# A change to a kernel

A Trainium2 kernel in raw Bass. Each change is traced through the code before it is run; then its result is given, and at the end why.

## The inputs

From the reference program:

~~~python
D_MODEL = 1024
BATCH = 1
SEQ = 512
DEPTH = 1
HEAD_DIM = 64
A_HEADS = 6
A_BRANCHES = ((128, 1), (512, 4), (2048, 16))
B_HEADS = 4
B_KEY_DIM = 32
B_VAL_DIM = 64
B_GATE_RANK = 16
B_GATE_TAU = 16.0
B_CHUNK = 16
C_HEADS = 6
C_BLOCK = 256
C_TOPK = 3
C_QCHUNK = 16
REL_BUCKETS = 32
REL_MAX_DIST = 2048
D_FF = 4 * D_MODEL
EPS = 1e-6
NEG_INF = -1e30
A_WIDTH = A_HEADS * HEAD_DIM
B_QK = B_HEADS * B_KEY_DIM
B_WIDTH = B_HEADS * B_VAL_DIM
C_WIDTH = C_HEADS * HEAD_DIM
MIX_WIDTH = A_WIDTH + B_WIDTH + C_WIDTH
IN_SIZES = (A_WIDTH, A_WIDTH, A_WIDTH, B_QK, B_QK, B_WIDTH, B_WIDTH, B_GATE_RANK, C_WIDTH, C_WIDTH, C_WIDTH)
IN_WIDTH = sum(IN_SIZES)
DEPTH_2 = 2
CTX_LEN = 256
GRID_W = 64
FOURIER_GROUPS = 4
FOURIER_GD = 64
FOURIER_W = FOURIER_GROUPS * FOURIER_GD
ATT_HEADS = 8
ATT_KV_HEADS = 2
ATT_GROUP = ATT_HEADS // ATT_KV_HEADS
ATT_W = ATT_HEADS * HEAD_DIM
ATT_KV_W = ATT_KV_HEADS * HEAD_DIM
HG_HEADS = 4
HG_DK = 64
HG_DV = 64
HG_W = HG_HEADS * HG_DK
def setup_inputs(seed=0):
    out = dict(first_inputs(seed))
    for name, value in second_inputs(seed + 1).items():
        if name != "x":
            out[name + "_2"] = value
    return out
def setup_inputs(seed=0):
    import zlib
    import numpy as np
    out = dict(_drawn_inputs(seed))
    spreads = {}
    factors = {'norm1_w': 2.951,
     'gla_b_a': 3.081,
     'gla_norm_w': 6.65,
     'q_norm_2': 8.0,
     'k_norm_2': 8.0,
     'hg_norm_2': 7.691,
     'final_norm_2': 2.707}
    for name, (base, spread) in spreads.items():
        noise = np.random.default_rng([zlib.crc32(name.encode()), seed]).standard_normal(out[name].shape)
        drawn = base * np.exp(spread * noise) if base else spread * noise
        out[name] = __import__('jax').numpy.asarray(drawn.astype(out[name].dtype))
    for name, factor in factors.items():
        out[name] = (out[name] * factor).astype(out[name].dtype)
    return out
~~~

## The kernel

This version passes the check below. Parts that the changes do not touch are left out, as marked.

~~~python
import math
from contextlib import ExitStack
import numpy as np
import concourse.bass as bass
from concourse import mybir
F32 = mybir.dt.float32
F32R = mybir.dt.float32r
I32 = mybir.dt.int32
ALU = mybir.AluOpType
ACT = mybir.ActivationFunctionType
AX = mybir.AxisListType
P = 128
D = 1024
KT = D // P
SEQ = 512
CTX = 256
TOK = SEQ + CTX
# ... lines 18 to 21 left out
PW = 256
# ... lines 23 to 30 left out
LAYERS = 2
STRIP = 640
Z_FLOOR = -43.0
EXP_CAP = 85.0
SUB = 16
CH = 32
# ... lines 37 to 43 stand in the diff
    phases = {}
    def t_panel(w, col, cols, writer, tile, parts, row=0, kt=KT):
        return (w, row, kt, col, cols, [("T", m, writer, tile + m, parts) for m in range(cols // P)])
    def tok_panel(w, col, cols, out, tiles):
        return (w, 0, KT, col, cols, [("tok", t, "tok", out, None) for t in tiles])
# ... lines 49 to 86 left out
    return phases
def panel_places():
    places, size = {}, {}
    for name, panels in w_panels().items():
# ... lines 91 to 100 stand in the diff
             for (w, row, c0), (at, kt, ncol) in panel_places().items() if w == name]
    return np.concatenate(parts)
def blocks_kernel(nc, dram, out_t):
    phases = w_panels()
    places = panel_places()
    def panel_src(w, row, c0):
        o, kt, ncol = places[w, row, c0]
        return dram[w][o:o + P * kt * ncol].rearrange("(p k n) -> p k n", p=P, k=kt)
# ... lines 109 to 127 stand in the diff
        fence = ctx.enter_context(nc.sbuf_tensor("fence", [P, (nc.sbuf_usable_end - base) // 4 - 32], F32))
        del fence
        def put(name, shape, dt=F32, offset=None):
            size = 4 * math.prod(shape[1:])
            if offset is None:
                offset = at[0]
# ... lines 134 to 136 left out
        class Signal:
            def __init__(self, handle, base=0, tally=None):
                self.sem, self.base, self.tally = handle, base, [0] if tally is None else tally
            def at(self, n):
                return self.base + n
            def up(self):
                self.tally[0] += 1
                return self.tally[0]
        def sem(name):
            return Signal(ctx.enter_context(nc.semaphore(name)))
        x, _ = put("x", [P, KT, SEQ])
        xc, xc_at = put("xc", [P, KT, CTX])
        raw, raw_at = put("raw", [P, 3, KT, PW])
        w_hi, w_at = put("w_hi", [P, 2, KT, PW], F32R)
        w_lo, _ = put("w_lo", [P, 2, KT, PW], F32R)
        a_hi, hi_at = put("a_hi", [P, KT, TOK], F32R)
        a_lo, lo_at = put("a_lo", [P, KT, TOK], F32R)
        proj, proj_at = put("proj", [P, 17, TOK])
        tok_at = proj_at + 15 * TOK * 4
        tok2 = nc.alloc_sbuf_tensor_at("tok2", [P, NT, 384], F32, offset=tok_at)
        at[0] = proj_at + 54 * 1024
# ... lines 158 to 161 left out
        cols, _ = put("cols", [P, NCOLS])
        ident, _ = put("ident", [P, P])
        ones, _ = put("ones", [P, P])
        head_mean, _ = put("head_mean", [P, P])
        ones_r, _ = put("ones_r", [P, P], F32R)
# ... lines 167 to 174 stand in the diff
        s_at = at[0]
        assert s_at + 15 * 1024 <= nc.sbuf_usable_end, (s_at, nc.sbuf_usable_end)
        def over(name, shape, offset, dt=F32):
            assert offset + 4 * math.prod(shape[1:]) <= nc.sbuf_usable_end
            return nc.alloc_sbuf_tensor_at(name, shape, dt, offset=offset)
        K = 1024
        sq = over("sq", [P, 2, TOK], s_at)
        tmp = over("tmp", [P, 2, TOK], s_at + 6 * K)
        rstd = over("rstd", [P, TOK], s_at + 12 * K)
        pt = over("pt", [P, 2, 2, SEQ], s_at)
# ... lines 185 to 193 stand in the diff
        final_sq = [over(f"final_sq{k}", [P, SEQ], lo_at + (5 + k) * TOK * 4) for k in range(2)]
        final_root = over("final_root", [P, SEQ], s_at)
        roots, both_scales, eps_sq = small[:, 128:136], small[:, 136:144], small[:, 144:145]
        turned_ident = over("turned_ident", [P, P], s_at + 14 * K)
# ... lines 198 to 244 left out
        r_tmp = over("r_tmp", [P, SEQ], tok_at)
        r_cos = over("r_cos", [P, SEQ], tok_at + 2 * K)
        r_sin = over("r_sin", [P, SEQ], tok_at + 4 * K)
        turn = over("turn", [P, P], tok_at + 6 * K)
# ... lines 249 to 254 stand in the diff
        s_load = sem("constants_loaded")
        s_raw = [sem(f"raw_loaded{i}") for i in range(3)]
        s_four_tables = [sem(f"fourier_tables_loaded{l}") for l in range(LAYERS)]
# ... lines 258 to 270 stand in the diff
        s_out = sem("output_stored")
        s_end = {e: sem(f"stage_end_{e}") for e in ("pe", "act", "dve")}
        a_step = sem("act_step")
        v_step = sem("dve_step")
# ... lines 275 to 281 left out
        def stage_end(eng, name):
            stage_of[name] += 1
            eng.drain().then_inc(s_end[name].sem, 1)
            eng.wait_ge(s_end["pe"].sem, stage_of[name])
            eng.wait_ge(s_end["act"].sem, stage_of[name])
            eng.wait_ge(s_end["dve"].sem, stage_of[name])
        jobs = []
        for name in order:
            for i in where[name]:
                if stream[i][0] == "ada":
                    continue
                w, row, kt, c0, ncol, js = stream[i]
                for j in js:
                    jobs.append((i, j))
        ACT_WRITES = ("proj", "tok")
        third_of_in2 = {where[f"in2_{l}"][2]: l for l in range(LAYERS)}
        s_rope_tables = [sem(f"rotary_tables_loaded{l}") for l in range(LAYERS)]
# ... lines 299 to 305 stand in the diff
            job_of.setdefault(i, []).append(n)
            if j[2] in ACT_WRITES:
                n_act += 1
                freed.append((s_fa, n_act))
# ... lines 310 to 316 stand in the diff
                n_dve += 1
                freed.append((s_fd, n_dve))
        slot_of, before_in = [], []
        sums_of, sums_after = {("norm", 0): PS[3], ("norm", 2): PS[0]}, {}
# ... lines 321 to 343 left out
        def span(parts):
            return slice(SEQ if "x" not in parts else 0, TOK if "c" in parts else SEQ)
        block = ctx.enter_context(nc.Block())
        @block.sync
        def _(sp):
            sp.dma_start(cols[:], dram["cols"]).then_inc(s_cols.sem, 16)
            for c in range(X_CHUNKS):
                sp.dma_start(x[:, 2 * c:2 * c + 2, :], dram["x"][:, 2 * c:2 * c + 2, :]).then_inc(s_x[c].sem, 16)
            for n, panel in enumerate(stream):
                if n == 1:
# ... lines 354 to 363 stand in the diff
                    l = after_scans[n] - 1
                    sp.wait_ge(s_end["pe"].sem, 3 + 2 * l)
                    for dst, src in ((f_feat[:], dram["f_feat"]), (w_four[:], dram[f"w_four_{l}"].rearrange("(h p) n -> p h n", p=P)),
                                     (f_tab[:], dram["f_tab"]), (f_tab_c[:], dram["f_tab_c"])):
                        sp.dma_start(dst, src).then_inc(s_four_tables[l].sem, 16)
                    sp.wait_ge(s_free.sem, s_free.at(after_scans[n]))
                if n >= 3:
                    if stream[n - 3][0] == "ada":
                        sp.wait_ge(s_ada.sem, ada_rank[n - 3] + 1)
                    else:
# ... lines 374 to 380 stand in the diff
                    src = panel_src(w, row, c0)
                    sp.dma_start(raw[:, n % 3, 0:kt, 0:ncol], src).then_inc(s_raw[n % 3].sem, 16)
        N_CONST = 7
# ... lines 384 to 412 left out
        def local(stage, name):
            kind, i = stage
            if (kind, name) not in stage_sems:
                stage_sems[kind, name] = sem(f"{kind}_{name}")
            shared = stage_sems[kind, name]
            return Signal(shared.sem, sum(int(made(kind, j, name)) for j in range(i)), shared.tally)
# ... lines 419 to 433 left out
        def norm_square(a, st, parts, k):
# ... lines 435 to 439 left out
            for n, (src, own, dst, c) in enumerate(parts_of(parts)):
                end = n == len(parts) - 1
                tell = sqd if end else a_step
# ... lines 443 to 463 left out
        def norm_act(a, st, parts, vec, then=None):
# ... lines 465 to 490 left out
        def norm_dve(v, st, parts, vec):
            scaled, high, low = (local(st, s) for s in ("scaled", "high", "low"))
            root = local(st, "root")
            turns = [(n, part, k) for n, part in enumerate(parts_of(parts)) for k in range(KT)]
            def lower(n, part, k):
                src, own, dst, c = part
# ... lines 497 to 499 left out
                nc.vector.scalar_tensor_tensor(a_lo[:, k, dst], tmp[:, k % 2, dst], vec(k, c)[1],
                                                    a_hi[:, k, dst].bitcast(F32), ALU.add, ALU.subtract).then_inc(low.sem, 1)
                v.wait_ge(low.sem, low.up())
            for m, (n, part, k) in enumerate(turns):
                src, own, dst, c = part
                v.wait_ge(root.sem, root.at(n + 1))
                nc.vector.scalar_tensor_tensor(tmp[:, k % 2, dst], src[:, k, own], vec(k, c)[0],
                                                    rstd[:, dst], ALU.mult, ALU.mult).then_inc(scaled.sem, 1)
# ... lines 508 to 511 left out
        def final_dve(v, st, name):
            root = local(st, "root")
            v.wait_ge(root.sem, root.at(1))
            for k in range(KT):
                done = local(st, "done") if st[0] == "norm" else v_step
                r = rstd if st[0] == "norm" else final_root
                nc.vector.scalar_tensor_tensor(x[:, k, :], x[:, k, :], col(name, k), r[:, 0:SEQ],
                                                    ALU.mult, ALU.mult).then_inc(done.sem, 1)
# ... lines 520 to 538 left out
        def pass_tick(beside, n=1):
            for _ in range(n):
                if beside is not None:
                    next(beside, None)
# ... lines 543 to 549 stand in the diff
                m = rank[i]
                hi, lo = w_hi[:, m % 2], w_lo[:, m % 2]
                b_hi, b_lo = operand(i)
                p.wait_ge(s_lo.sem, m + 1)
                def product(n, k, only=None):
                    kind, idx, writer, tile, parts = jobs[n][1]
                    ps = slot(n)
# ... lines 557 to 568 left out
                    if k == kt - 1 and only in (None, last_part):
                        mm.then_inc(s_acc.sem, 1)
                    if only in (None, "x") and (kind == "T" or k % 4 == 3):
                        pass_tick(beside)
                def slot_free(n):
                    if before_in[n] is not None:
                        sem_, count_ = freed[before_in[n]]
# ... lines 576 to 607 left out
                else:
                    for n in job_of[i]:
                        slot_free(n)
                        for k in range(kt):
# ... lines 612 to 674 stand in the diff
            i = mains[m]
            w, row, kt, c0, ncol, _ = stream[i]
            a.wait_ge(s_raw[i % 3].sem, s_raw[i % 3].at(16 * (i // 3 + 1)))
            if m >= 2:
                if job_of[mains[m - 2]][-1] + 1 > 0:
                    a.wait_ge(s_acc.sem, s_acc.at(job_of[mains[m - 2]][-1] + 1))
            nc.scalar.activation(w_hi[:, m % 2, 0:kt, 0:ncol], raw[:, i % 3, 0:kt, 0:ncol], ACT.Copy).then_inc(s_hi.sem, 1)
            a.wait_ge(s_hi.sem, s_hi.up())
        later_split = [rank[where[name][0]] for name in ("out1", "out2_0", "out2_1")]
        def gemm_act(a, name, norms=(), beside=None, context=None):
            first_block = name == "in1"
            if name.startswith("out"):
# ... lines 687 to 693 stand in the diff
                ncol = stream[i][4]
                for n in job_of[i]:
                    kind, idx, writer, tile, parts = jobs[n][1]
                    ps = slot(n)
                    pass_tick(beside, KT if kind == "T" else 2)
                    if norms and writer.startswith("resid"):
                        if tile == 0 and not name.startswith("out"):
                            nc.scalar.preload_act_table_set("natural_log_exp_and_others")
                        if name != "ff1_1":
                            a.wait_ge(freed[n][0].sem, freed[n][1])
                        for norm in norms:
# ... lines 705 to 713 stand in the diff
                        if first_block and (tile < 3 or 11 <= tile < 14):
                            scale = HD ** -0.5
                        if first_block and tile == 6:
                            scale = 32 ** -0.5
                        gate = tile in ((8, 9) if first_block else (13, 14))
                        nc.scalar.activation(dst, ps[:, span(parts)], ACT.Silu if gate else ACT.Copy, scale=scale).then_inc(s_fa.sem, 1)
# ... lines 720 to 722 left out
                    elif writer == "tok":
                        dst = (tok1 if first_block else tok2)[:, idx, tile:tile + ncol]
                        nc.scalar.activation(dst, ps[:, 0:ncol], ACT.Copy).then_inc(s_fa.sem, 1)
                        a.wait_ge(s_fa.sem, s_fa.up())
                    elif writer == "gate":
                        if hid_count(n) > 0:
# ... lines 729 to 737 stand in the diff
                run(beside)
        hid_index = {}
        silu_index = {}
        for n, (i, j) in enumerate(jobs):
            if j[2] in ("relu2", "up"):
                hid_index[n] = len(hid_index)
            if j[2] == "gate":
# ... lines 745 to 762 stand in the diff
                    if writer in ACT_WRITES or writer == "gate":
                        continue
                    if writer.startswith("resid") and tile >= 2:
                        for norm in norms:
                            norm_add(v, *norm, tile - 1)
                    v.wait_ge(s_acc.sem, s_acc.at(n + 1))
                    ps = slot(n)
                    pp = parts_of(parts)
                    sp_ = span(parts)
                    if writer.startswith("resid"):
                        for q, (dst, own, src, c) in enumerate(pp):
                            tell = s_fd if q == len(pp) - 1 else v_step
                            if writer == "resid":
                                nc.vector.tensor_tensor(dst[:, tile, own], ps[:, src], dst[:, tile, own], ALU.add).then_inc(tell.sem, 1)
                                v.wait_ge(tell.sem, tell.up())
                            else:
                                o = (16 if writer == "resid_a" else 40) + tile
                                nc.vector.scalar_tensor_tensor(dst[:, tile, own], ps[:, src], mods[:, l, o, c:c + 1],
                                                                    dst[:, tile, own], ALU.mult, ALU.add).then_inc(tell.sem, 1)
                                v.wait_ge(tell.sem, tell.up())
# ... lines 783 to 794 stand in the diff
                        v.wait_ge(s_relu.sem, s_relu.up())
                    v.wait_ge(s_hhi.sem, s_hhi.at(h + 1))
                    nc.vector.tensor_tensor(hid_lo[:, tile, sp_], tmp[:, h % 2, sp_],
                                                 hid_hi[:, tile, sp_].bitcast(F32), ALU.subtract).then_inc(low.sem, 1)
                    v.wait_ge(low.sem, low.up())
# ... lines 800 to 910 left out
        def att_pe(p, st, plan, end=1.0):
# ... lines 912 to 922 left out
            def scores(u):
# ... lines 924 to 932 left out
                ps = scores_ps(plan, u)
# ... lines 934 to 938 left out
            def turned(s):
# ... lines 940 to 952 left out
                for h in range(2):
                    ps = turned_ps(2 * s + h)
# ... lines 955 to 984 left out
            def sums(g):
# ... lines 986 to 993 left out
                for part in range(1 if causal else 2):
                    for h in range(2):
                        src = acc(plan, g, h) if part == 0 else pt[:, s % 2, h, :]
# ... lines 997 to 1018 left out
        def att_dve(v, st, plan, end=1.0):
# ... lines 1020 to 1022 left out
            def maximum(u):
# ... lines 1024 to 1028 left out
                ps = scores_ps(plan, u)
# ... lines 1030 to 1040 left out
            for s in range(att_ticks(plan)):
# ... lines 1042 to 1046 left out
                late = 1 if causal else 3
# ... lines 1048 to 1053 left out
        def att_pool(pool, st, plan, end=1.0):
# ... lines 1055 to 1067 left out
            def add(s):
# ... lines 1069 to 1094 left out
        def att_act(a, st, plan, end=1.0):
# ... lines 1096 to 1098 left out
            def strip(head):
                src = bass.AP(bias_dram, head * STRIP, [[1, P], [1, SEQ]])
# ... lines 1101 to 1201 left out
        def scan_dve(v, st, ss):
# ... lines 1203 to 1328 left out
            R = lambda n: local(("read", st[1]), n)
# ... lines 1330 to 1347 left out
        def scan_act(a, st, ss):
# ... lines 1349 to 1405 left out
            R = lambda n: local(("read", st[1]), n)
            s = ss[-1]
            own = s.own
            for k in range(READ_TICKS):
                if k == 0:
                    a.wait_ge(S("out").sem, S("out").at(len(hs)))
                    for h in range(2):
                        tell = R("squared") if h == 1 else a_step
# ... lines 1414 to 1426 left out
        def scan_pe(p, st, ss):
# ... lines 1428 to 1430 left out
            def step(n, k):
# ... lines 1432 to 1436 left out
                if k == 6:
# ... lines 1438 to 1441 left out
                    order = [("cross", 0, CH), ("left", 0, SUB), ("right", SUB, CH)] if s.back else [("all", 0, CH), ("cross", SUB, CH)]
                    for what, lo, hi in order:
                        for t in range(s.n_out):
                            for j in range(4):
                                c0 = P * t + CH * j
# ... lines 1447 to 1481 left out
                if k == 10:
# ... lines 1483 to 1493 left out
                    def incoming(t, j, r, close):
                        o = (r // 2) * s.own // 4 + CH * t
                        c0 = P * t + CH * j
# ... lines 1497 to 1520 left out
            R = lambda n: local(("read", st[1]), n)
# ... lines 1522 to 1536 left out
        def mix_act(a, i):
            M = lambda n: local(("mix", i), n)
            for k in range(KT):
                src = mix_source(i, k)
                n = TOK if i == 1 else SEQ
                nc.scalar.activation(a_hi[:, k, 0:n], src, ACT.Copy).then_inc(M("high").sem, 1)
        def mix_dve(v, i):
            M = lambda n: local(("mix", i), n)
            for k in range(KT):
                src = mix_source(i, k)
                n = TOK if i == 1 else SEQ
                v.wait_ge(M("high").sem, M("high").at(k + 1))
                nc.vector.tensor_tensor(a_lo[:, k, 0:n], src, a_hi[:, k, 0:n].bitcast(F32), ALU.subtract).then_inc(M("low").sem, 1)
# ... lines 1550 to 1583 left out
                    mm.then_inc(S("feat").sem, 1)
# ... lines 1585 to 1615 left out
                    a.wait_ge(S("feat").sem, S("feat").at(t + 1))
# ... lines 1617 to 1640 left out
        def early_pe(p, l):
            S = lambda n: local(("early", l), n)
            plan = att2[l]
            for tick in range(early_ticks(l)):
# ... lines 1645 to 1667 left out
                if 0 <= u < len(plan["units"]) and not odd:
                    g, _, i, part = plan["units"][u]
# ... lines 1670 to 1721 left out
        def early_dve(v, l):
# ... lines 1723 to 1725 left out
            def maximum(u):
                g, _, i, part = plan["units"][u]
# ... lines 1728 to 1752 left out
                        gain = col("kn", l) if tile == 6 else qn_scaled[:, l:l + 1]
# ... lines 1754 to 1785 left out
        def _(pool):
            def split(i):
                w, row, kt, c0, ncol, _ = stream[i]
# ... lines 1789 to 1791 left out
                for piece in range(pieces):
                    ks = slice(piece * kt // pieces, (piece + 1) * kt // pieces)
                    tell = s_lo if piece == pieces - 1 else o_step
                    pool.tensor_tensor(w_lo[:, m % 2, ks, 0:ncol], raw[:, i % 3, ks, 0:ncol],
                                       w_hi[:, m % 2, ks, 0:ncol].bitcast(F32), ALU.subtract).then_inc(tell.sem, 1)
# ... lines 1797 to 1806 left out
        def _(p):
            p.wait_ge(s_setup.sem, 1)
# ... lines 1809 to 1820 left out
            for l in range(LAYERS):
# ... lines 1822 to 1826 left out
                for g in range(3):
                    gemm_pe(p, f"ff2_{l}_{g}", [(("norm", 5 + 2 * l), "xc" if l == 0 else "x")] if g == 2 else ())
            stage_end(p, "pe")
# ... lines 1830 to 1841 stand in the diff
            run(norm_act(a, ("norm", 0), "x", norm_plan("norm1")[1], "in1"))
            a.wait_ge(local(("setup", 0), "bias_out").sem, local(("setup", 0), "bias_out").at(2))
            act.dma_start(bias_dram[:, :], bias_row[:]).then_inc(s_load_bias.sem, 16)
            act.dma_start(turned_ident[:], dram["turned_ident"]).then_inc(s_turned_ident.sem, 16)
# ... lines 1846 to 1850 left out
            act.dma_start(xc[:], dram["xc"]).then_inc(local(("load", 0), "ctx").sem, 16)
            gemm_act(a, "out1", [(("norm", 1), "x")])
            run(norm_act(a, ("norm", 1), "x", norm_plan("norm2")[1], "ff1_0"))
            nc.scalar.activation(roots, cols[:, COLS["final1"][0]:COLS["final1"][0] + KT], ACT.Square).then_inc(a_step.sem, 1)
# ... lines 1855 to 1885 left out
        def _(dve):
# ... lines 1887 to 1892 left out
            v.wait_ge(v_step.sem, v_step.up())
            nc.vector.memset(lbs[:], 0.0).then_inc(v_step.sem, 1)
# ... lines 1895 to 1902 stand in the diff
            v.wait_ge(v_step.sem, v_step.up())
            v.wait_ge(s_cols.sem, s_cols.at(16))
            o = COLS["lb"][0]
            lbv = cols[:, o:o + 8].rearrange("p (d l h) -> p d l h", d=2, l=2)
            sg = small[:, 48:52].rearrange("p (d h) -> p d h", d=2)
            nc.vector.tensor_tensor(sg, lbv[:, :, 1, :], lbv[:, :, 0, :], ALU.subtract).then_inc(s_setup.sem, 1)
# ... lines 1909 to 1915 stand in the diff
            v.wait_ge(v_step.sem, v_step.up())
            for k in range(1, KT - 1):
# ... lines 1918 to 1921 left out
            for c in range(2):
                half = slice(c * STRIP // 2, (c + 1) * STRIP // 2)
                nc.vector.tensor_tensor(bias_row[:, half], PS[c][0:12, 512:512 + STRIP // 2], bias_add[:, half],
                                        ALU.add).then_inc(local(("setup", 0), "bias_out").sem, 1)
# ... lines 1926 to 1930 left out
            gemm_dve(v, "out1", norms=[(("norm", 1), "x")])
            norm_dve(v, ("norm", 1), "x", norm_plan("norm2")[1])
            nc.vector.memset(eps_sq, EPS * EPS).then_inc(v_step.sem, 1)
            v.wait_ge(v_step.sem, v_step.up())
            def plus_one(l, c0):
                w = mods[:, l, c0:c0 + 8, :]
                nc.vector.tensor_scalar(w, w, 1.0, None, ALU.add).then_inc(v_step.sem, 1)
                v.wait_ge(v_step.sem, v_step.up())
# ... lines 1939 to 1945 stand in the diff
                    v.wait_ge(v_step.sem, v_step.up())
# ... lines 1947 to 1957 stand in the diff
                branch(scan_dve(v, ("scan", 1 + l), scans[l]), other_dve(v, l))
                stage_end(v, "dve")
# ... lines 1960 to 2015 left out
def kernel(**inputs):
# ... lines 2017 to 2021 left out
    feat = lambda a: _np.asarray(a).reshape(-1, P).T
    per_head = lambda a: _np.tile(a.T, (2, 1))
    packed = {
        "norm1": feat(g["norm1_w"][0]), "norm2": feat(g["norm2_w"][0]), "final1": feat(g["final_norm_w"]),
        "final2": feat(g["final_norm_2"]), "gla_b": feat(g["gla_b_a"][0]), "gla_norm": feat(g["gla_norm_w"][0]),
# ... lines 2027 to 2033 stand in the diff
        "xc": g["ctx_2"][0].T.reshape(KT, P, CTX).transpose(1, 0, 2),
        "cols": _np.concatenate([packed[n] for n in COLS], 1),
        "rel": g["rel_bias"], "w_a2": g["gla_w_a2"][0], "w_in": g["w_in"][0], "w_out": g["w_out"][0],
        "w_ff1": g["w_ff1"][0], "w_ff2": g["w_ff2"][0],
# ... lines 2038 to 2046 stand in the diff
    dram = {n[3:]: nc.dram_tensor(n, a.shape, _mybir.dt.from_np(a.dtype), kind="ExternalInput").ap()
            for n, a in arrays.items()}
    out = nc.dram_tensor("out_t", (D, SEQ), _mybir.dt.float32, kind="ExternalOutput").ap()
# ... lines 2050 to 2052 left out
~~~

## The check

Each version is built for the chip and then run in the instruction-level simulator with its race detector on. The run must end, and the outputs must be finite and agree with the reference within bounds. A version can fail by a data race, a semaphore race, a deadlock, NaN or inf, wrong values, a read of memory that it has not written, or a refusal by the build. The simulator fills memory that was never written with NaN and refuses most reads of bytes that still belong to an earlier tile. The race detector takes semaphore waits and drains, with what follows from them, as order. Queue order serves between TensorE's matmuls and transposes, except in the row-tile case below; on another engine it does not order a compute instruction's write after an earlier compute instruction's read, whatever the distance. It also counts as data races, when nothing orders them, two engines on one PSUM bank and 32-partition quadrant, reads included; two matmuls from different row tiles of one tiling mode into one bank and quadrant; and two Pool instructions in which different Q7 cores both read or both write the same 16 partitions, the cores being counted from each operand's start partition. A wait on an engine's compute instruction covers its earlier compute instructions. Most reads of SBUF or PSUM bytes last written under another tensor's name are refused, padding included.

## Change 1, to the kernel above

~~~diff
--- before.py
+++ after.py
@@ -37,7 +37,7 @@
 LAG = 6
 COLS = {}
 for _name, _n in (("norm1", 8), ("norm2", 8), ("final1", 8), ("final2", 8), ("gla_b", 1), ("gla_norm", 2),
-                  ("qn", 2), ("kn", 2), ("hgn", 2), ("lb", 8), ("b_ada", 96), ("c", 16), ("sel", 8)):
+                  ("qn", 2), ("kn", 2), ("hgn", 2), ("lb", 8), ("b_ada", 96), ("sel", 8)):
     COLS[_name] = (sum(n for _, n in COLS.values()), _n)
 NCOLS = sum(n for _, n in COLS.values())
 def w_panels():
@@ -91,10 +91,10 @@
         for w, row, kt, c0, ncol, _ in panels:
             places[w, row, c0] = (size.get(w, 0), kt, ncol)
             size[w] = size.get(w, 0) + P * kt * ncol
-    for l in range(LAYERS):
-        for i in range(6 * D // PW):
-            places[f"w_ada_{l}", 0, i * PW] = (i * P * KT * PW, KT, PW)
     return places
+def lay_turned(a):
+    a = np.asarray(a)
+    return a.reshape(D, 6 * D // PW, PW // P, P).transpose(1, 3, 2, 0).reshape(-1)
 def lay_panels(name, a):
     a = np.asarray(a)
     parts = [a[row:row + kt * P, c0:c0 + ncol].reshape(kt, P, ncol).transpose(1, 0, 2).reshape(-1)
@@ -109,19 +109,21 @@
     order = list(phases)
     ada = [("ada", l, i) for l in range(LAYERS) for i in range(6 * D // PW)]
     stream, where, n_ada = [], {}, 0
-    ada_in_first = 12
+    ADA_BOTH = 32
+    ada_until = {"in1": 12, "out1": 16, "ff1_0": 24, "ff1_1": ADA_BOTH, "ff2_0_0": 44, "ff2_0_1": len(ada)}
     for name in order:
         where[name] = []
-        for panel in phases[name]:
+        for m, panel in enumerate(phases[name]):
             where[name].append(len(stream))
             stream.append(panel)
-            if n_ada < (ada_in_first if name == "in1" else len(ada)):
+            if n_ada < ada_until.get(name, 0) and (name, m) != ("in1", 0):
                 where[name].append(len(stream))
                 stream.append(ada[n_ada])
                 n_ada += 1
     mains = [i for i, s in enumerate(stream) if s[0] != "ada"]
     rank = {i: n for n, i in enumerate(mains)}
     ada_rank = {i: n for n, i in enumerate(i for i, s in enumerate(stream) if s[0] == "ada")}
+    name_of = {i: name for name in order for i in where[name]}
     with ExitStack() as ctx:
         base = nc.sbuf_base + (-nc.sbuf_base) % 64
         at = [base]
@@ -167,8 +169,7 @@
         masks, _ = put("masks", [P, 2, CH], I32)
         reset, _ = put("reset", [P, TOK])
         mods, _ = put("mods", [P, LAYERS, 48, 2])
-        silu_c = nc.alloc_sbuf_tensor_at("silu_c", [P, KT, 38], F32, offset=proj_at + 50 * 1024)
-        ada_rows = nc.alloc_sbuf_tensor_at("ada_rows", [P, PW], F32, offset=proj_at + 50 * 1024 + 1280)
+        c_rows = nc.alloc_sbuf_tensor_at("c_rows", [2 * KT, P], F32, offset=proj_at + 50 * 1024)
         small, _ = put("small", [P, 160])
         lbs, _ = put("lbs", [P, LAYERS, 2, 2, 2])
         zero, eps, one = small[:, 0:1], small[:, 1:2], small[:, 2:3]
@@ -185,9 +186,13 @@
         inverse = over("inverse", [P, SEQ], s_at + 8 * K)
         junk = over("junk", [P, SEQ], s_at + 10 * K)
         k_swap = over("k_swap", [P, TOK], s_at + 12 * K)
+        ada_products = over("ada_products", [P, 4, PW], s_at + 4 * K)
+        c_wide = over("c_wide", [P, KT, TOK], hi_at)
+        c_late = over("c_late", [P, D], proj_at + 48 * K)
+        ada_room = over("ada_room", [P, KT, TOK], proj_at + KT * TOK * 4)
         acc1 = over("acc1", [P, 2, SEQ], lo_at + 9 * K)
         acc2 = over("acc2", [P, 2, 2, SEQ], hi_at)
-        bdiag1 = [over("bdiag1_0", [P, 2, SEQ], w_at + 28 * K, F32R), over("bdiag1_1", [P, 2, SEQ], hi_at + 9 * K, F32R)]
+        bdiag1 = [over("bdiag1_0", [P, 2, SEQ], w_at + 28 * K, F32R), over("bdiag1_1", [P, 2, SEQ], lo_at + 13 * K, F32R)]
         shift = over("shift", [P, 4, SEQ], hi_at + 8 * K, F32R)
         strips = over("strips", [P, 4, SEQ], xc_at)
         final_sums = over("final_sums", [P, SEQ], lo_at + 7 * TOK * 4)
@@ -249,6 +254,7 @@
         swap = over("swap", [P, P], tok_at + 6 * K + 512)
         PS = [ctx.enter_context(nc.psum_tensor(f"PS{i}", [P, 1024], F32)) for i in range(4)]
         bias_dram = nc.dram_tensor("bias_dram", [12, STRIP], F32)
+        c_dram = nc.dram_tensor("c_dram", [2 * KT, P], F32)
         X_CHUNKS = KT // 2
         s_cols = sem("columns_loaded")
         s_x = [sem(f"x_loaded{c}") for c in range(X_CHUNKS)]
@@ -258,13 +264,17 @@
         s_hi = sem("w_hi_ready")
         s_lo = sem("w_lo_ready")
         s_ada = sem("ada_panel_used")
-        s_adar = sem("ada_rows_copied")
-        s_adac = sem("ada_columns_turned")
-        s_adao = sem("ada_columns_out")
+        s_c = sem("c_rows_loaded")
+        s_c_silu = sem("c_rows_activated")
+        s_c_stored = sem("c_rows_stored")
+        s_c_wide = sem("c_on_all_partitions")
+        s_c_late = sem("c_loaded_again")
         s_acc = sem("tile_accumulated")
         s_fa = sem("tile_out_by_act")
         s_fd = sem("tile_out_by_dve")
         s_relu = sem("hidden_computed")
+        s_rect = sem("hidden_rectified")
+        s_sqr = sem("hidden_squared")
         s_hhi = sem("hidden_hi")
         s_setup = sem("setup_by_dve")
         s_setup_a = sem("setup_by_act")
@@ -299,7 +309,7 @@
         after_scans = {where[f"out2_{l}"][0]: l + 1 for l in range(LAYERS)}
         s_free = sem("scan_room_free")
         job_of = {}
-        n_act = n_dve = n_hid = n_silu = 0
+        n_act = n_dve = n_hid = n_silu = n_rect = 0
         s_silu = sem("gate_activated")
         freed = []
         for n, (i, j) in enumerate(jobs):
@@ -310,7 +320,10 @@
             elif j[2] == "gate":
                 n_silu += 1
                 freed.append((s_silu, n_silu))
-            elif j[2] in ("relu2", "up"):
+            elif j[2] == "relu2":
+                n_rect += 1
+                freed.append((s_rect, n_rect))
+            elif j[2] == "up":
                 n_hid += 1
                 freed.append((s_relu, n_hid))
             else:
@@ -354,10 +367,19 @@
                     for dst, name in ((onehot, "onehot"), (rel, "rel"), (bias_add, "bias_add"), (ident, "ident"),
                                       (head_mean, "head_mean"), (masks, "masks"), (reset, "reset")):
                         sp.dma_start(dst[:], dram[name]).then_inc(s_load.sem, 16)
+                if panel[0] == "ada" and ada_rank[n] == 0:
+                    sp.wait_ge(s_c_stored.sem, s_c_stored.at(16))
+                    for c in range(2):
+                        sp.dma_start(c_wide[:, 4 * c:4 * c + 4, SEQ:TOK], bass.AP(c_dram, c * D, [[0, P], [PW, 4], [1, PW]])).then_inc(s_c_wide.sem, 16)
+                if panel[0] == "ada" and ada_rank[n] == ADA_BOTH:
+                    for e in ("pe", "act", "dve"):
+                        sp.wait_ge(s_end[e].sem, 4)
+                    sp.dma_start(c_late[:], bass.AP(c_dram, 0, [[0, P], [1, D]])).then_inc(s_c_late.sem, 16)
                 if n in third_of_in2:
                     l = third_of_in2[n]
                     sp.wait_ge(s_acc.sem, s_acc.at(job_of[where[f"in2_{l}"][0]][0]))
-                    sp.wait_ge(s_adac.sem, s_adac.at(len(ada) // 4))
+                    if l == 1:
+                        sp.wait_ge(s_ada.sem, s_ada.at(len(ada)))
                     for dst, src in ((r_cos[:], dram["cos"]), (r_sin[:], dram["sin"]), (turn[:], dram["turn"]), (swap[:], dram["swap"])):
                         sp.dma_start(dst, src).then_inc(s_rope_tables[l].sem, 16)
                 if n in after_scans:
@@ -374,7 +396,7 @@
                         sp.wait_ge(s_lo.sem, rank[n - 3] + 1)
                 if panel[0] == "ada":
                     _, l, i = panel
-                    src = panel_src(f"w_ada_{l}", 0, i * PW)
+                    src = dram[f"w_ada_{l}"][i * PW * D:(i + 1) * PW * D].rearrange("(p k n) -> p k n", p=P, k=KT)
                     sp.dma_start(raw[:, n % 3], src).then_inc(s_raw[n % 3].sem, 16)
                 else:
                     w, row, kt, c0, ncol, _ = panel
@@ -543,7 +565,6 @@
         def gemm_pe(p, name, norms=(), beside=None):
             for i in where[name]:
                 if stream[i][0] == "ada":
-                    ada_pe(p, i)
                     continue
                 p.wait_ge(s_raw[i % 3].sem, 16 * (i // 3 + 1))
                 w, row, kt, c0, ncol, _ = stream[i]
@@ -612,63 +633,26 @@
                             product(n, k)
             for norm in norms:
                 norm_pe(p, *norm)
-            if any(i in ada_rank for i in where[name]):
-                ada_end_pe(p, name)
             if beside is not None:
                 run(beside)
-        ADA_ROWS, ADA_COLS = PS[2][:, 512:512 + PW], PS[3][:, 512:528]
-        ada_left = [0]
-        def ada_turn(p, g):
-            o = COLS["sel"][0]
-            p.wait_ge(s_adar.sem, s_adar.at(g + 1))
-            if g >= 1:
-                p.wait_ge(s_adao.sem, s_adao.at(g))
+        def ada_dve(v, i):
+            n = ada_rank[i]
+            _, la, c0 = stream[i]
+            v.wait_ge(s_raw[i % 3].sem, s_raw[i % 3].at(16 * (i // 3 + 1)))
+            if n == 0:
+                v.wait_ge(s_c_wide.sem, s_c_wide.at(32))
+            if n == ADA_BOTH:
+                v.wait_ge(s_c_late.sem, s_c_late.at(16))
             for m in range(PW // P):
-                mm = p.matmul(ADA_COLS[:, 8 * m:8 * m + 8], ada_rows[:, m * P:(m + 1) * P], cols[:, o:o + 8],
-                              start=True, stop=True)
-            mm.then_inc(s_adac.sem, 1)
-        def ada_pe(p, i):
-            n = ada_rank[i]
-            g, q = divmod(n, 4)
-            if g > ada_left[0]:
-                ada_turn(p, g - 1)
-                ada_left[0] = g
-            p.wait_ge(s_raw[i % 3].sem, s_raw[i % 3].at(16 * (i // 3 + 1)))
-            if n == 0:
-                p.wait_ge(s_setup_a.sem, 1)
-            if g >= 1 and q == 0:
-                p.wait_ge(s_adar.sem, s_adar.at(g))
-            for k in range(KT):
-                j = k % 4
-                mm = p.matmul(ADA_ROWS[32 * j:32 * j + 32, :], silu_c[:, k, 6 - 2 * q:38 - 2 * q], raw[:, i % 3, k, :],
-                              start=q == 0 and k < 4, stop=q == 3 and k >= 4)
-            mm.then_inc(s_ada.sem, 1)
-        def ada_end_pe(p, name):
-            g = max(ada_rank[i] for i in where[name] if i in ada_rank) // 4
-            ada_turn(p, g)
-            ada_left[0] = g + 1
-        def ada_act(a, i):
-            g, q = divmod(ada_rank[i], 4)
-            if q < 3:
-                return
-            a.wait_ge(s_ada.sem, s_ada.at(4 * g + 4))
-            if g >= 1:
-                a.wait_ge(s_adac.sem, s_adac.at(g))
-            nc.scalar.activation(ada_rows[:], ADA_ROWS, ACT.Copy).then_inc(s_adar.sem, 1)
-        def ada_dve(v, i):
-            g, q = divmod(ada_rank[i], 4)
-            if q < 3:
-                return
-            _, la, c = stream[i]
-            v.wait_ge(s_adac.sem, s_adac.at(g + 1))
-            t = 2 * (c - 3)
-            o = COLS["b_ada"][0] + la * 48 + t
-            for m in range(2):
-                tell = s_adao if m == 1 else v_step
-                bias_ = cols[:, o:o + 8].rearrange("p (q m) -> p q m", m=2)[:, :, m:m + 1].to_broadcast([P, 4, 2])
-                nc.vector.tensor_tensor(mods[:, la, t:t + 8, :].rearrange("p (q m) c -> p q m c", m=2)[:, :, m, :],
-                                        ADA_COLS[:, 8 * m:8 * m + 8].rearrange("p (q c) -> p q c", c=2), bias_, ALU.add).then_inc(tell.sem, 1)
-                v.wait_ge(tell.sem, tell.up() if m == 0 else s_adao.at(g + 1))
+                w = raw[:, i % 3, 4 * m:4 * m + 4, :]
+                t = 2 * c0 + m
+                bias_ = cols[:, COLS["b_ada"][0] + la * 48 + t:COLS["b_ada"][0] + la * 48 + t + 1]
+                for c in ((1, 0) if n < ADA_BOTH else (0,)):
+                    vec = c_wide[:, 4 * c:4 * c + 4, SEQ:TOK] if n < ADA_BOTH else c_late.rearrange("p (k n) -> p k n", n=PW)
+                    products = w if c == 0 else ada_products[:] if name_of[i] == "in1" else ada_room[:, 0:4, SEQ:TOK]
+                    tell = s_ada if m == PW // P - 1 and c == 0 else v_step
+                    nc.vector.tensor_tensor_reduce(products, w, vec, 1.0, bias_, ALU.mult, ALU.add, mods[:, la, t, c:c + 1]).then_inc(tell.sem, 1)
+                    v.wait_ge(tell.sem, tell.up())
         def act_split(a, m):
             if m >= len(mains):
                 return
@@ -687,7 +671,6 @@
                 nc.scalar.preload_act_table_set("natural_log_exp_and_others")
             for i in where[name]:
                 if stream[i][0] == "ada":
-                    ada_act(a, i)
                     continue
                 if rank[i] + 1 not in later_split and not (i == where[name][0] and name in AFTER_NORM):
                     act_split(a, rank[i] + 1)
@@ -705,9 +688,8 @@
                             norm_square(a, *norm, tile)
                     if context is not None:
                         pass_tick(context, 1 if n == job_of[i][0] and i == where[name][0] else 0 if i == where[name][0] else KT)
-                    if writer in ("proj", "tok", "gate", "up"):
-                        if writer != "up":
-                            a.wait_ge(s_acc.sem, s_acc.at(n + 1))
+                    if writer in ("proj", "tok", "gate", "relu2"):
+                        a.wait_ge(s_acc.sem, s_acc.at(n + 1))
                     if writer == "proj":
                         dst = (proj1 if first_block else proj)[:, tile, span(parts)]
                         scale = 1.0
@@ -729,9 +711,19 @@
                             a.wait_ge(s_relu.sem, s_relu.at(hid_count(n)))
                         nc.scalar.activation(sq[:, tile % 2, span(parts)], ps[:, span(parts)], ACT.Silu).then_inc(s_silu.sem, 1)
                         a.wait_ge(s_silu.sem, s_silu.up())
+                    if writer == "relu2":
+                        h = hid_index[n]
+                        low = local(("hid", 0), "low")
+                        nc.scalar.activation(sq[:, h % 2, span(parts)], ps[:, span(parts)], ACT.Relu).then_inc(s_rect.sem, 1)
+                        a.wait_ge(s_rect.sem, s_rect.at(h + 1))
+                        if h >= 2:
+                            a.wait_ge(low.sem, low.at(h - 1))
+                        nc.scalar.activation(tmp[:, h % 2, span(parts)], sq[:, h % 2, span(parts)], ACT.Square).then_inc(s_sqr.sem, 1)
+                        a.wait_ge(s_sqr.sem, s_sqr.at(h + 1))
                     if writer in ("up", "relu2"):
                         h = hid_index[n]
-                        a.wait_ge(s_relu.sem, s_relu.at(h + 1))
+                        if writer == "up":
+                            a.wait_ge(s_relu.sem, s_relu.at(h - relu_base + 1))
                         nc.scalar.activation(hid_hi[:, tile, span(parts)], tmp[:, h % 2, span(parts)], ACT.Copy).then_inc(s_hhi.sem, 1)
                         a.wait_ge(s_hhi.sem, s_hhi.up())
             if beside is not None:
@@ -745,18 +737,11 @@
                 silu_index[n] = len(silu_index)
         relu_base = sum(1 for _, j in jobs if j[2] == "relu2")
         def hid_count(n):
-            return relu_base + max(0, silu_index[n] - 1)
+            return max(0, silu_index[n] - 1)
         def gemm_dve(v, name, l=0, norms=()):
-            late = None
-            for i in where[name] + [None]:
-                if late is not None and (i is None or stream[i][0] == "ada"):
-                    ada_dve(v, late)
-                    late = None
-                if i is None:
-                    break
+            for i in where[name]:
                 if stream[i][0] == "ada":
-                    late = i
-                if stream[i][0] == "ada":
+                    ada_dve(v, i)
                     continue
                 for n in job_of[i]:
                     kind, idx, writer, tile, parts = jobs[n][1]
@@ -783,12 +768,7 @@
                         continue
                     h = hid_index[n]
                     low = local(("hid", 0), "low")
-                    if writer == "relu2":
-                        nc.vector.tensor_scalar(sq[:, 0, sp_], ps[:, sp_], 0.0, None, ALU.max).then_inc(v_step.sem, 1)
-                        v.wait_ge(v_step.sem, v_step.up())
-                        nc.vector.tensor_tensor(tmp[:, h % 2, sp_], sq[:, 0, sp_], sq[:, 0, sp_], ALU.mult).then_inc(s_relu.sem, 1)
-                        v.wait_ge(s_relu.sem, s_relu.up())
-                    else:
+                    if writer == "up":
                         if silu_index[n - 2] + 1 > 0:
                             v.wait_ge(s_silu.sem, s_silu.at(silu_index[n - 2] + 1))
                         nc.vector.tensor_tensor(tmp[:, h % 2, sp_], ps[:, sp_], sq[:, tile % 2, sp_], ALU.mult).then_inc(s_relu.sem, 1)
@@ -1830,12 +1810,12 @@
         @block.scalar
         def _(act):
             a = act
+            act.dma_start(c_rows[:], dram["c"]).then_inc(s_c.sem, 16)
             act.dma_start(w_a2[:], dram["w_a2"]).then_inc(s_wa2.sem, 16)
-            o = COLS["c"][0]
-            a.wait_ge(s_cols.sem, s_cols.at(16))
-            a.wait_ge(s_setup.sem, s_setup.at(1))
-            nc.scalar.activation(silu_c[:, :, 6:8], cols[:, o:o + 16].rearrange("p (k c) -> p k c", c=2), ACT.Silu).then_inc(s_setup_a.sem, 1)
-            a.wait_ge(s_setup_a.sem, s_setup_a.up())
+            a.wait_ge(s_c.sem, s_c.at(16))
+            nc.scalar.activation(c_rows[:], c_rows[:], ACT.Silu).then_inc(s_c_silu.sem, 1)
+            a.wait_ge(s_c_silu.sem, s_c_silu.at(1))
+            act.dma_start(c_dram[:, :], c_rows[:]).then_inc(s_c_stored.sem, 16)
             a.wait_ge(s_setup.sem, s_setup.at(2))
             nc.scalar.activation(small[:, 48:52], small[:, 48:52], ACT.Sigmoid).then_inc(s_setup_a.sem, 1)
             a.wait_ge(s_setup_a.sem, s_setup_a.up())
@@ -1895,8 +1875,6 @@
             v.wait_ge(v_step.sem, v_step.up())
             nc.vector.memset(lbs[:, :, :, :, 1:2], 1.0).then_inc(v_step.sem, 1)
             v.wait_ge(v_step.sem, v_step.up())
-            nc.vector.memset(silu_c[:], 0.0).then_inc(v_step.sem, 1)
-            v.wait_ge(v_step.sem, v_step.up())
             nc.vector.memset(ones[:], 1.0).then_inc(s_setup.sem, 1)
             v.wait_ge(s_setup.sem, s_setup.up())
             nc.vector.tensor_copy(ones_r[:], ones[:]).then_inc(v_step.sem, 1)
@@ -1909,7 +1887,7 @@
             v.wait_ge(s_setup.sem, s_setup.up())
             nc.vector.tensor_scalar(qn_scaled, cols[:, COLS["qn"][0]:COLS["qn"][0] + 2], HD ** -0.5, None, ALU.mult).then_inc(v_step.sem, 1)
             v.wait_ge(v_step.sem, v_step.up())
-            v.wait_ge(s_setup_a.sem, s_setup_a.at(2))
+            v.wait_ge(s_setup_a.sem, s_setup_a.at(1))
             nc.vector.tensor_copy(lbs[:, 1, :, :, 0], sg).then_inc(v_step.sem, 1)
             v.wait_ge(v_step.sem, v_step.up())
             nc.vector.tensor_scalar(lbs[:, 1, :, :, 1], sg, -1.0, 1.0, ALU.mult, ALU.add).then_inc(v_step.sem, 1)
@@ -1939,7 +1917,6 @@
             for g in range(4):
                 gemm_dve(v, f"ff1_{g}", norms=FF1_NORMS.get(g, ()))
                 if g == 1:
-                    v.wait_ge(s_adao.sem, s_adao.at(2))
                     plus_one(0, 8)
                     nc.vector.tensor_tensor(both_scales, mods[:, 0, 8:16, 0], cols[:, COLS["final1"][0]:COLS["final1"][0] + KT],
                                             ALU.mult).then_inc(v_step.sem, 1)
@@ -1947,11 +1924,12 @@
                     norm_dve(v, ("norm", 2), *norm_plan("mod_a", 0))
             for l in range(LAYERS):
                 norm_dve(v, ("norm", 3 + 2 * l), *norm_plan("mod_a" if l else "final_mod_a", l))
+                if l == 1:
+                    plus_one(1, 32)
                 if l == 0:
                     final_dve(v, ("final", 0), "final1")
-                    v.wait_ge(s_adao.sem, s_adao.at(len(ada) // 4))
-                    for layer, c0 in ((0, 32), (1, 8), (1, 32)):
-                        plus_one(layer, c0)
+                    plus_one(0, 32)
+                    plus_one(1, 8)
                 run(early_dve(v, l))
                 stage_end(v, "dve")
                 shift_dve(v, l)
@@ -2027,7 +2005,6 @@
         "qn": per_head(g["q_norm_2"]), "kn": per_head(g["k_norm_2"]), "hgn": per_head(g["hg_norm_2"]),
         "lb": feat(g["hg_lb_logits_2"]), "b_ada": feat(g["b_ada_2"]),
         "sel": _np.eye(32, dtype=_np.float32)[_np.arange(P) % 32, 0:8],
-        "c": _np.stack([feat(g["c_2"][0]), feat(g["c_ctx_2"])], 2).reshape(P, 16),
     }
     arrays = {
         "x": g["x"][0].T.reshape(KT, P, SEQ).transpose(1, 0, 2),
@@ -2038,9 +2015,11 @@
     }
     for l in range(LAYERS):
         arrays |= {f"w_in2_{l}": g["w_in_2"][l], f"w_out2_{l}": g["w_out_2"][l], f"w_gate_{l}": g["w_gate_2"][l],
-                   f"w_up_{l}": g["w_up_2"][l], f"w_down_{l}": g["w_down_2"][l], f"w_ada_{l}": g["w_ada_2"][l],
+                   f"w_up_{l}": g["w_up_2"][l], f"w_down_{l}": g["w_down_2"][l],
                    f"w_four_{l}": g["w_four_2"][l]}
     arrays |= {n: lay_panels(n, arrays[n]) for n in {w for w, _, _ in panel_places()}}
+    arrays |= {f"w_ada_{l}": lay_turned(g["w_ada_2"][l]) for l in range(LAYERS)}
+    arrays["c"] = _np.concatenate([g["c_2"][0].reshape(KT, P), g["c_ctx_2"].reshape(KT, P)])
     arrays |= constants()
     nc = _bacc.Bacc("TRN2", target_bir_lowering=False, num_devices=1)
     arrays = {f"in_{n}": _np.ascontiguousarray(a) for n, a in arrays.items()}
~~~

### Trace

1. The diff in order, one line each:
   - `COLS` loses "c".
   - `places` loses the ada panels, and `lay_turned` is added.
   - `ada_until` spreads the 48 ada panels over phases, with `ADA_BOTH = 32`.
   - `silu_c` and `ada_rows` give way to `c_rows` at `proj_at` + 50K.
   - `ada_products`, `c_wide`, `c_late` and `ada_room` are new overlays, and `bdiag1_1` moves to `lo_at` + 13K.
   - `c_dram` and its load semaphores are new; `s_adar`, `s_adac` and `s_adao` go.
   - `relu2` counts on the new `s_rect`.
   - The sync queue loads `c_wide` and `c_late`, and the rotary wait becomes `s_ada` at 48 for l == 1.
   - The PE/ACT ada code goes; `ada_dve` uses `tensor_tensor_reduce`.
   - Relu and square move from DVE to ACT, and `hid_count` loses `relu_base`.
   - Scalar setup loads, activates and stores c; DVE setup loses one memset.
   - The `s_adao` waits go, and `plus_one(1, 32)` moves to l == 1.
   - The host arrays change layout.

2. Layout of the weights. `lay_turned` reshapes [1024, 6144] to (1024, 24, 2, 128) and transposes to (panel, partition, m, d). One partition then holds m*1024 + d. The load views this as k = 8, n = 256, so `raw[:, i % 3, 4 * m:4 * m + 4, :]` is exactly the 1024 inputs for output `2 * c0 + m`. `c_dram` rows 0 to 7 are c and rows 8 to 15 are c_ctx; offset `c * D` selects each. The indices agree.

3. Path of c. ACT loads `c_rows`, waits for `s_c` 16, applies Silu, waits for `s_c_silu` 1, then stores with `s_c_stored`. The sync queue waits for 16 before its two reads. The two loads raise `s_c_wide` to 32, and DVE waits for 32 at n == 0. Both DMAs must therefore have landed in full, so sharing that semaphore is harmless.

4. Could `c_wide` meet `a_hi`? Its columns are `SEQ:TOK`. The printed first-stage writes, `mix_act` with i == 0 included, cover 0:512. `bdiag1_1` formerly lay at `hi_at` + 9K to 13K, which contains context columns from 11K; it now lies at `lo_at` + 13K to 17K, just above `acc1` (9K to 13K). The last reader is n = 31 in `ff1_1`, before DVE begins `norm_dve` of norm 2, whose context writes by ACT depend on DVE's scaled results. Overlays in lines 198 to 244 are not shown.

5. Does a product buffer race? In `in1`, `ada_products` occupies `s_at` + 4K to 8K, across `sq` and `tmp`. DVE has finished norm 0, whose root depends on the PE sums over `sq`, and whose last low parts follow ACT's high parts. In `out1` and `ff1`, `ada_room` takes only context columns beyond 24K of the proj area, while the first block's hidden values use x columns. Its other neighbours at that offset are not all shown. For c = 0 the product is written in place on `raw`, after the c = 1 pass has read it. `s_ada` rises once per panel, at m = 1 and c = 0, and the sync queue waits for `ada_rank + 1` before reloading.

6. `c_late` covers `proj_at` + 48K to 52K. For l = 0 the rotary tables there are used before the three stage-end waits of 4. For l = 1, `r_cos` at 47K and `r_sin` at 49K are loaded only after `s_ada` reaches 48. That reuse is ordered.

7. The relu move. For h = 0, ACT waits for `s_acc`, writes `sq[0]`, waits for `s_rect` 1, squares into `tmp[0]`, waits for `s_sqr` 1, and copies to `hid_hi`. At h = 2 it waits for `low` 1, so DVE has read `tmp[0]`. The last h behaves alike. PE's slot reuse waits on the `s_rect` count. In the gated block, `s_relu` starts from zero: silu index 2 waits for 1, and the hidden copy waits for `h - relu_base + 1`. The counts are consistent. Pairing a PSUM read with an SBUF write on ACT is legal.

8. Panel counts per phase: `in1` reaches 12, `out1` 16, `ff1_0` 24, `ff1_1` 32, `ff2_0_0` 44 and `ff2_0_1` 48. Layer 0 is n = 0 to 23 and layer 1 is n = 24 to 47. The loop `for c in ((1, 0) if n < ADA_BOTH else (0,))` writes both columns of `mods` for n = 0 to 31. For layer 1 this covers tiles 0 to 15. Tiles 16 to 47 of layer 1 receive column 0 only.

9. Who reads column 1 of those tiles? `plus_one` takes `w = mods[:, l, c0:c0 + 8, :]`, which is both columns.
   - (0, 8) reads n = 4 to 7, both columns written.
   - (0, 32) reads n = 16 to 19, both written.
   - (1, 8) reads n = 28 to 31, both written, the last being n = 31.
   - (1, 32) reads tiles 32 to 39, from n = 40 to 43, where c is only 0.
   
   The call `plus_one(1, 32)` therefore reads `mods[:, 1, 32:40, 1]`, 8 values per partition that `ada_dve` never writes.

10. Could another line fill them? `mods` is its own `put` of [P, 2, 48, 2]. The printed memsets are `lbs`, `ones` and `eps_sq`; the removed one filled `silu_c`. The former `ada_dve` wrote both columns through `[P, 4, 2]` outputs for every group, so the earlier version needed no fill. Lines 1887 to 1892 are hidden, but no printed line initialises `mods`. The tensor_scalar thus adds 1.0 to bytes that still hold the simulator's NaN fill. Unused results would not excuse the read.

11. The moved call comes after `norm_dve` of norm 5 and before `early_dve(v, 1)`, on an unconditional path. Its column 0 data is ready, since all 48 panels were consumed by the end of the `ff2_0` phases. No timing affects the missing column.

12. Ranking: the c loads, in-place products and relu handoff close on their waits. The overlay neighbours in hidden lines remain only a possibility. The certain fault is the unwritten second column read by `plus_one(1, 32)`. The forecast is a refusal for never-written memory, which could also be reported as NaN on the way.

Verdict before the run: it reads memory that it has not written, or goes out of bounds (chance of passing: 12 in 100).

### Result

The version read memory that it had not written, or went out of bounds.

~~~text
RuntimeError: Attempt to read data for sbuf tensor mods_69 (id: 27) accessed memory that's partially uninitialized
~~~

## Trying a fix

Step 9 found it: the message names `mods_69` as partially uninitialized, which fits `mods[:, 1, 32:40, 1]`, read by `plus_one(1, 32)`. A repair can limit that call to column 0. Testing the first panel against `ADA_BOTH` inside `plus_one` covers every caller.

~~~diff
--- before.py
+++ after.py
@@ -1912,5 +1912,6 @@
             v.wait_ge(v_step.sem, v_step.up())
             def plus_one(l, c0):
-                w = mods[:, l, c0:c0 + 8, :]
+                both = l * 6 * D // PW + c0 // 2 < ADA_BOTH
+                w = mods[:, l, c0:c0 + 8, 0:2 if both else 1]
                 nc.vector.tensor_scalar(w, w, 1.0, None, ALU.add).then_inc(v_step.sem, 1)
                 v.wait_ge(v_step.sem, v_step.up())
~~~

The first panels of the four calls are 4, 16, 28 and 40, so only `plus_one(1, 32)` narrows to column 0, which panels 40 to 43 write. The other calls end at panel 31 at the latest and keep both columns. No count or space changes. The risk is a later read of column 1 in left-out lines, or an overlay fault that the refusal hid; both look less likely than a pass. Chance of passing: 82 in 100.

The patched version passed the check.

The pass confirms that limiting `plus_one(1, 32)` to column 0 cures the fault: the unwritten bytes are no longer read. The patched version was not run on a chip. The patch adds no wait and gives up nothing of the change. Column 1 of layer 1's tiles 16 to 47 stays unwritten, and no read of it was reported. Limiting the call was not the only possible repair: a memset of `mods` before the first panel would be another; it was not tried.

## Why change 1 failed

The deciding rule is that most reads of bytes never written are refused, this one on VectorE included, even where the result is unused; it comes from the check. Before the change, the old `ada_dve` wrote both columns of every group, which protected this call. On a chip the instruction would likely add 1.0 elementwise to unused leftovers and leave column 0 intact, so the objection is likely the checker's alone; that was not run.

The trace in hindsight. The forecast before the run was right. Step 9 decided it, on step 8's count; steps 10 and 11 excluded a printed fill and showed the call unconditional. Step 8's totals per phase rest partly on left-out panel lists, though the fault needs only the n of each panel. Steps 4 and 5 left overlay neighbours open in hidden lines; the patched version's pass reports no fault there in the simulator. Step 10's doubt about hidden initialisation of `mods` is settled by the message together with that pass.

To carry over. When a change stops producing one column of a table for later panels, map every slice that reads the table, in place or not, back to its panel numbers, including columns whose results are unused.
